# A change to a kernel

A Trainium2 kernel in raw Bass. Each change is traced through the code before it is run; then its result is given, and at the end why.

## The inputs

From the reference program:

~~~python
D_MODEL = 1024
BATCH = 1
SEQ = 512
DEPTH = 1
HG_HEADS = 4
HG_KDIM = 128
HG_VDIM = 128
HG_WIDTH = HG_HEADS * HG_VDIM
HG_FDIM = HG_HEADS * HG_KDIM
HG_CHUNK = 64
ATT_HEADS = 4
ATT_HEAD_DIM = 128
ATT_WIDTH = ATT_HEADS * ATT_HEAD_DIM
IDX_HEADS = 8
IDX_DIM = 64
INDEX_TOPK_MAX = 256
QUERY_BLOCK = 128
D_MIX = HG_WIDTH + ATT_WIDTH
ROPE_THETA = 500000.0
ROPE_FRACTION = 4
D_FF = -(-8 * D_MODEL // (3 * 256)) * 256
N_MOD = 6
EPS = 1e-6
IN_SIZES = (HG_FDIM, HG_FDIM, HG_WIDTH, HG_WIDTH,
            ATT_WIDTH, ATT_WIDTH, ATT_WIDTH,
            IDX_HEADS * IDX_DIM, IDX_DIM, IDX_HEADS)
D_IN = sum(IN_SIZES)
kernel_name = "hymba_hgrn2_dsa_block"
_drawn_inputs = setup_inputs
def setup_inputs(seed: int = 0) -> dict:
    key = jax.random.key(seed)
    ks = jax.random.split(key, 20)
    nrm = lambda k, shape, s: jax.random.normal(k, shape, jnp.float32) * s
    gain = lambda k, shape: 1.0 + 0.02 * jax.random.normal(k, shape, jnp.float32)
    x = nrm(ks[0], (BATCH, SEQ, D_MODEL), 1.0)
    c = nrm(ks[1], (BATCH, D_MODEL), 1.0)
    positions = (jnp.arange(SEQ, dtype=jnp.int32)[None, :]
                 + jax.random.randint(ks[2], (BATCH, 1), 0, 4096, dtype=jnp.int32))
    return {
        "x": x,
        "c": c,
        "positions": positions,
        "w_ada": nrm(ks[3], (DEPTH, D_MODEL, N_MOD * D_MODEL), 0.5 * D_MODEL ** -0.5),
        "b_ada": nrm(ks[4], (DEPTH, N_MOD * D_MODEL), 0.01),
        "norm_pre_mix": gain(ks[5], (DEPTH, D_MODEL)),
        "norm_post_mix": gain(ks[6], (DEPTH, D_MODEL)),
        "norm_pre_ffn": gain(ks[7], (DEPTH, D_MODEL)),
        "norm_post_ffn": gain(ks[8], (DEPTH, D_MODEL)),
        "w_in": nrm(ks[9], (DEPTH, D_MODEL, D_IN), D_MODEL ** -0.5),
        "hgrn_lower_bound": nrm(ks[10], (DEPTH + 1, HG_FDIM), 1.0),
        "hgrn_out_norm": gain(ks[11], (DEPTH, HG_WIDTH)),
        "idx_k_norm_w": gain(ks[12], (DEPTH, IDX_DIM)),
        "idx_k_norm_b": nrm(ks[13], (DEPTH, IDX_DIM), 0.02),
        "w_out": nrm(ks[14], (DEPTH, D_MIX, D_MODEL), D_MIX ** -0.5),
        "w_ffn_in": nrm(ks[15], (DEPTH, D_MODEL, 2 * D_FF), D_MODEL ** -0.5),
        "w_ffn_out": nrm(ks[16], (DEPTH, D_FF, D_MODEL), D_FF ** -0.5),
    }
def setup_inputs(seed=0):
    import zlib
    import numpy as np
    out = dict(_drawn_inputs(seed))
    spreads = {}
    factors = {'b_ada': 3.092,
     'norm_pre_mix': 4.832,
     'norm_post_mix': 8.0,
     'norm_pre_ffn': 22.583,
     'norm_post_ffn': 35.699,
     'hgrn_out_norm': 8.0,
     'idx_k_norm_w': 8.0,
     'idx_k_norm_b': 8.0}
    for name, (base, spread) in spreads.items():
        noise = np.random.default_rng([zlib.crc32(name.encode()), seed]).standard_normal(out[name].shape)
        drawn = base * np.exp(spread * noise) if base else spread * noise
        out[name] = __import__('jax').numpy.asarray(drawn.astype(out[name].dtype))
    for name, factor in factors.items():
        out[name] = (out[name] * factor).astype(out[name].dtype)
    return out
~~~

## The kernel

This version passes the check below. Parts that the changes do not touch are left out, as marked.

~~~python
from contextlib import ExitStack
import numpy as np
import concourse.bass as bass
from concourse import mybir
P = 128
D_MODEL = 1024
SEQ = 512
HG_HEADS = 4
ATT_HEADS = 4
HEAD = 128
IDX_HEADS = 8
IDX_DIM = 64
# ... lines 13 to 16 left out
KT = D_MODEL // P
TT = SEQ // P
# ... lines 19 to 23 left out
G_HG, G_ATT, G_OUT, G_FIN, G_FOUT = 8, 24, 36, 44, 88
# ... lines 25 to 28 left out
SUM_LOADS, SUMS = 12, 24
# ... lines 30 to 34 left out
NEG = -1e30
TAKEN = -3e38
C_BADA, C_PRE_MIX, C_PRE_FFN, C_ONORM, C_LB = 0, 48, 56, 64, 68
N_PRM = 76
def build(nc, x, c, positions, w_ada, b_ada, norm_pre_mix, norm_post_mix, norm_pre_ffn, norm_post_ffn, w_in,
# ... lines 40 to 42 left out
    ds = bass.ds
    ctx = ExitStack()
    with ctx:
# ... lines 46 to 53 left out
        mix = sb("mix", KT * SEQ)
        act = sb("act", FT * SEQ)
        res = sb("res", 5376)
        score = sb("score", 1152)
        bias = sb("bias", 1280)
        rope = sb("rope", 2048)
        adaw = sb("adaw", 4 * ADA_COLS)
        ada_rows = sb("ada_rows", ADA_COLS)
        silu_pad = sb("silu_pad", KT * 32)
# ... lines 63 to 65 left out
        ident = sb("ident", P)
        ones = sb("ones", P)
# ... lines 68 to 71 left out
        prm = sb("prm", N_PRM)
        rc = sb("rc", 4)
        knorm = sb("knorm", 2)
        mod = sb("mod", 48)
        scale_mix, scale_ffn = sb("scale_mix", KT), sb("scale_ffn", KT)
# ... lines 77 to 85 left out
        def part(t, at, n=SEQ):
            return t[:, at:at + n]
        f_, q_sig, q_raw, g_sig, g_raw, q_f, k_b, tot, i_t, i_tok, o_sq, o_rstd, o_n = (
            part(act, n * SEQ) for n in range(13))
        att_hg = act[:, 13 * SEQ:13 * SEQ + 2560]
        at_diag = att_hg.rearrange("p (c x) -> p c x", x=SEQ + P)[:, :, 0:P]
        xn = part(act, 0, TT * D_MODEL)
        xt = part(mix, 0, KT * SEQ)
# ... lines 94 to 102 stand in the diff
        xr = part(res, 0, TT * D_MODEL)
        iq = part(res, 0, 2048)
        ik, ikw, r_tmp = part(res, 2048), part(res, 2560), part(res, 3072)
        r_tmp2 = part(res, 4608)
        relu = [part(res, 3584), part(res, 4096), r_tmp, r_tmp2]
        blk = part(res, 5120, P)
        pt = part(res, 0, 2048)
        aq, ak, av, av_tok = part(res, 2048), part(res, 2560), part(res, 3072), part(res, 3584)
        p_off = [4096, 4224, 4480, 4864]
        probs = [part(res, p_off[t], P * (t + 1)) for t in range(TT)]
        gate_mix = part(score, 0, 1024)
        s_off = [None, 0, 256, 640]
        b_off = [0, 128, 384, 768]
        sc_t = [None] + [part(score, s_off[t], P * (t + 1)) for t in range(1, TT)]
        bias_t = [part(bias, b_off[t], P * (t + 1)) for t in range(TT)]
        cos_h, sin_h, cos_i, sin_i = (part(rope, n * SEQ) for n in range(4))
        sum_slot = [part(adaw, 0, 2048), part(act, 6656, 2048)]
# ... lines 120 to 123 left out
        ps = [ctx.enter_context(nc.psum_tensor(f"ps{b}", [P, SEQ], f32)) for b in range(8)]
# ... lines 125 to 132 left out
        sum_loaded, sum_used = [sem(f"sum_loaded{n}") for n in range(2)], sem("sum_used")
        mix_zero, ffn_zero, mix_bias, ffn_bias = (sem(n) for n in ("mix_zero", "ffn_zero", "mix_bias", "ffn_bias"))
        post_loaded, tail_loaded, tail_k = sem("post_loaded"), sem("tail_loaded"), sem("tail_k")
        ada_used, mod_ok, scale_ok = sem("ada_used"), sem("mod_ok"), sem("scale_ok")
        start_rows, start_cols, start_mod, start_scale = (sem(n) for n in (
            "start_rows", "start_cols", "start_mod", "start_scale"))
        ada_sum = sem("ada_sum")
        w_loaded = [sem(f"w_loaded{s}") for s in range(4)]
        hi_ok, lo_ok, group_done = sem("hi_ok"), sem("lo_ok"), sem("group_done")
# ... lines 142 to 153 left out
        top_max, top_rep, bias_ok = sem("top_max"), sem("top_rep"), sem("bias_ok")
# ... lines 155 to 158 left out
        o_mm, osq_ok, oss_mm, oln_ok, ors_ok, on_ok, hg_out = (sem(n) for n in (
            "o_mm", "osq_ok", "oss_mm", "oln_ok", "ors_ok", "on_ok", "hg_out"))
        a_raw, a_swap, a_t, a_rope, v_mm, v_ok = (sem(n) for n in ("a_raw", "a_swap", "a_t", "a_rope", "v_mm", "v_ok"))
        lg_mm, lg_ok, nm_ok, exp_ok, ri_ok, p_ok, pt_mm, pt_ok, pv_mm, att_out = (sem(n) for n in (
# ... lines 163 to 165 left out
        xs_hi, xs_ok = sem("xs_hi"), sem("xs_ok")
        ysq_ok, yln_ok, yrs_ok, yt_ok, res_ok = (sem(n) for n in ("ysq_ok", "yln_ok", "yrs_ok", "yt_ok", "res_ok"))
# ... lines 168 to 173 left out
        def _(sp):
            def wait_apart(s, value):
                sp.wait_ge(s, value)
                sp.sem_inc(sp_waits, 1)
            sp.dma_start(c_rows[:, :], c.rearrange("o (n p) -> (o n) p", p=P)).then_inc(c_loaded, 16)
            for t in range(TT):
                sp.dma_start(xr[:, t * D_MODEL:(t + 1) * D_MODEL], x[0, t * P:(t + 1) * P, :]).then_inc(x_loaded[t], 16)
# ... lines 181 to 214 left out
            for k in (4, 5):
                sp.wait_ge(lo_ok, k - 3)
# ... lines 217 to 220 left out
            for k in (6, 7):
                sp.wait_ge(lo_ok, k - 3)
                load_idx(k)
            def load_cols(src, col, n, slot):
                sp.dma_start(w_raw[slot][:, 0:KT * n].rearrange("p (k n) -> p k n", k=KT),
                             src[0].rearrange("(k p) n -> p k n", p=P)[:, :, ds(col, n)]).then_inc(w_loaded[slot], 16)
            def load_rows(src, k, slot):
                sp.dma_start(w_raw[slot][:, :], src[0][ds(k * P, P), :]).then_inc(w_loaded[slot], 16)
            hg_cols = (COL_F, COL_Q, COL_I, COL_G)
            def load_hg(h, j):
                wait_apart(lo_ok, h * 4 + (G_HG - 3 + j))
                load_cols(w_in, h * P + hg_cols[j], P, j)
            def load_att(h, j):
                wait_apart(lo_ok, h * 3 + (G_ATT - 2 + j))
                load_cols(w_in, h * P + (COL_AQ, COL_AK, COL_AV)[j], P, j)
            def load_out(k):
                sp.wait_ge(lo_ok, G_OUT - 2 + min(k, 2) if k < 4 else G_OUT - 3 + k)
                load_rows(w_out, k, k % 4)
            w_ada_k = w_ada[0].rearrange("(k p) n -> p k n", p=P)
            def load_sum(n):
                col = (2, 3, 4)[n // 4] * D_MODEL
                if n == 0:
                    sp.wait_ge(ada_used, START_ADA)
                elif n == 1:
                    sp.wait_ge(o_mm, HG_HEADS)
                else:
                    sp.wait_ge(sum_used, 2 * n - 2)
                sp.dma_start(sum_slot[n % 2].rearrange("p (k n) -> p k n", k=2),
                             w_ada_k[:, 2 * (n % 4):2 * (n % 4) + 2, col:col + D_MODEL]).then_inc(sum_loaded[n % 2], 16)
            def load_tail(k):
                wait_apart(sum_used, k + SUMS)
                sp.dma_start(tail_slot, w_ada[0][ds(k * P, P), 5 * D_MODEL:6 * D_MODEL]).then_inc(tail_loaded, 16)
# ... lines 253 to 263 left out
            load_sum(0)
            sp.wait_ge(mix_zero, 1)
            sp.dma_start(sum_gate_mix[0:1, :], b_ada[0:1, 2 * D_MODEL:3 * D_MODEL]).then_inc(mix_bias, 16)
            load_att(0, 0)
            load_att(0, 1)
            load_att(0, 2)
            for j in range(3):
                load_att(1, j)
            load_sum(1)
            load_att(2, 0)
            load_att(2, 1)
            load_sum(2)
# ... lines 276 to 303 stand in the diff
                for u, (tile, half) in enumerate(((0, 0), (0, 1), (1, 0), (1, 1))):
                    wait_apart(lo_ok, i * 4 + (G_FIN - 3 + u))
                    load_cols(w_ffn_in, i * 256 + (half * D_FF + tile * P), P, u)
            with sp.Fori(0, KT) as i:
                load_fin(i)
                load_tail(i)
            with sp.Fori(KT, FT // 2) as i:
                load_fin(i)
            with sp.Fori(0, FT // 4) as i:
                for u in range(4):
                    wait_apart(lo_ok, i * 4 + (G_FOUT - 3 + u))
                    load_rows(w_ffn_out, i * 4 + u, u)
            for k in range(FT // 4 * 4, FT):
                sp.wait_ge(lo_ok, G_FOUT - 3 + k)
                load_rows(w_ffn_out, k, k % 4)
            for t in range(TT):
                sp.wait_ge(res_ok, 8 + 2 * (t + 1))
                sp.dma_start(out[0, t * P:(t + 1) * P, :], xr[:, t * D_MODEL:(t + 1) * D_MODEL]).then_inc(stored, 16)
            sp.wait_ge(stored, 16 * TT)
        @block.gpsimd
        def _(pool):
# ... lines 325 to 365 left out
            pool.memset(sum_gate_mix, 0.0).then_inc(mix_zero, 1)
# ... lines 367 to 369 left out
            pool.wait_ge(att_out, ATT_HEADS)
            pool.memset(sum_gate_ffn, 0.0).then_inc(ffn_zero, 1)
        @block.scalar
        def _(sc):
# ... lines 374 to 382 left out
            def row_stats(seen, t):
                n = TT * seen + t
                if seen:
                    sc.wait_ge(res_ok, 2 * (t + 1))
# ... lines 387 to 397 left out
                sc.activation(rstd[:, t:t + 1], rstd[:, t:t + 1], ACT.Exp, scale=-0.5).then_inc(rstd_ok, 1)
            def norm_hi(shift_at, scale_cols):
                for k in range(0, KT, 2):
# ... lines 401 to 404 left out
                    sc.activation(h32[(k + 1) % 4], ps[k + 1][:, :], ACT.Identity, scale=scale_cols[:, k + 1:k + 2],
                                  bias=mod[:, shift_at + k + 1:shift_at + k + 2]).then_inc(h32_odd, 1)
# ... lines 407 to 463 left out
            sc.activation(w_tok[:, :], ps[4][:, 0:IDX_HEADS * TT], ACT.Copy,
                          scale=float(IDX_HEADS ** -0.5 * IDX_DIM ** -0.5)).then_inc(wt_ok, 1)
# ... lines 466 to 517 left out
            def att_raw(h, js=(0, 1, 2)):
                for j, dst in ((j, (aq, ak, av)[j]) for j in js):
                    sc.wait_ge(group_done, h * 3 + (G_ATT + j + 1))
                    sc.activation(dst, ps[(1, 0, 1)[j]][:, :], ACT.Copy).then_inc(a_raw, 1)
# ... lines 522 to 525 left out
            def hg_body(h, last):
# ... lines 527 to 547 left out
                sc.activation(o_rstd, ps[4][:, :], ACT.Ln, scale=1.0 / HEAD, bias=eps[:, :]).then_inc(oln_ok, 1)
                sc.wait_ge(oln_ok, h + 1)
                sc.activation(o_rstd, o_rstd, ACT.Exp, scale=-0.5).then_inc(ors_ok, 1)
# ... lines 551 to 572 left out
            hg_body(HG_HEADS - 1, True)
            def split_x_hi(k):
                tile_k = slice(k * SEQ, (k + 1) * SEQ)
                sc.activation(h_hi[:, tile_k], mix[:, tile_k], ACT.Copy).then_inc(xs_hi, 1)
            def att_body(h, last):
                if last:
                    for k in range(4):
                        split_x_hi(k)
                        if k in (1, 2):
                            split_hi(1 + k, U_OUT[1 + k], G_OUT)
                sc.wait_ge(v_mm, h + 1)
                sc.activation(av_tok, ps[6][:, :], ACT.Copy).then_inc(v_ok, 1)
# ... lines 585 to 591 stand in the diff
                    sc.activation(probs[t], probs[t], ACT.Exp, bias=nmx[:, t:t + 1], scale=float(HEAD ** -0.5),
                                  accum_out=rs[:, t:t + 1]).then_inc(exp_ok, 1)
                    if t == 1 and not last:
                        att_raw(h + 1, (0,))
                    if t >= 2:
                        put_pt(t - 2)
                if not last:
                    att_raw(h + 1, (1,))
                put_pt(2)
                put_pt(3)
                if not last:
                    att_raw(h + 1, (2,))
# ... lines 604 to 610 stand in the diff
                    sc.wait_ge(att_out, ATT_HEADS)
                split_x_hi(k)
            def y_stats(seen, t):
                if t < TT - 1:
# ... lines 615 to 629 left out
                sc.activation(rstd[:, 4 + t:5 + t], ss[:, 9 + 2 * t:10 + 2 * t], ACT.Ln, scale=1.0 / D_MODEL,
                              bias=ss[:, 4 + t:5 + t]).then_inc(yln_ok, 1)
                sc.wait_ge(yln_ok, n + 1)
                sc.activation(rstd[:, 4 + t:5 + t], rstd[:, 4 + t:5 + t], ACT.Exp, scale=-0.5).then_inc(yrs_ok, 1)
            for k in range(4, KT):
                split_hi(k % 4, U_OUT[k % 4] + 1, G_OUT + k - 3)
            for t in range(TT):
                if t == TT - 1:
                    split_hi(0, U_FIN[0], G_FIN - 3)
                y_stats(0, t)
                if t == 0:
                    continue
                row_stats(1, t - 1)
            split_hi(1, U_FIN[1], G_FIN - 2)
            row_stats(1, TT - 1)
            norm_hi(24, scale_ffn)
            with sc.Fori(0, FT // 2) as i:
                for u in range(4):
                    if u < 2:
                        split_hi(u + 2, i + U_FIN[u + 2], i * 4 + (G_FIN + u - 1))
                    else:
                        split_hi(u - 2, i + (U_FIN[u - 2] + 1), i * 4 + (G_FIN + u - 1))
# ... lines 652 to 655 left out
            with sc.Fori(0, FT // 4) as i:
# ... lines 657 to 661 left out
        def _(ve):
            V = nc.vector
            def wait_apart(s, value):
                ve.wait_ge(s, value)
                ve.sem_inc(ve_waits, 1)
            def split_lo(g, slot, n=1024):
                ve.wait_ge(hi_ok, g + 1)
                V.tensor_tensor(w_lo[slot][:, 0:n], w_raw[slot][:, 0:n], w_hi[slot][:, 0:n].bitcast(f32),
                                ALU.subtract).then_inc(lo_ok, 1)
            def split_x_lo(k):
                ve.wait_ge(xs_hi, k + 1)
                part_k = slice(k * SEQ, (k + 1) * SEQ)
                V.tensor_tensor(h_lo[:, part_k], mix[:, part_k], h_hi[:, part_k].bitcast(f32),
                                ALU.subtract).then_inc(xs_ok, 1)
# ... lines 676 to 688 left out
            def angles(kind, second_half):
                a, turns = ang[2 * kind + 1], ang[2 * kind]
                if not second_half:
                    astep(V.tensor_scalar(a, pos, rc[:, 2 * kind:2 * kind + 1], None, ALU.mult))
                    astep(V.tensor_scalar(turns, a, float(1 / two_pi), None, ALU.mult))
                    astep(V.tensor_scalar(turns, turns, float(1.5 * 2 ** 23), None, ALU.add))
                    astep(V.tensor_scalar(turns, turns, float(1.5 * 2 ** 23), None, ALU.subtract))
                    for piece in (c1, c2, c3):
                        astep(V.scalar_tensor_tensor(out=a, in0=turns, scalar=-piece, in1=a, op0=ALU.mult, op1=ALU.add))
                    return
                astep(V.tensor_scalar(turns, a, float(np.pi / 2), None, ALU.add))
                astep(V.tensor_scalar(turn_fix, turns, float(np.pi), -two_pi, ALU.is_gt, ALU.mult))
                astep(V.tensor_tensor(turns, turns, turn_fix, ALU.add))
# ... lines 702 to 718 stand in the diff
                                           op1=ALU.add).then_inc(sum_used, 1)
            def add_tail(k):
                ve.wait_ge(tail_loaded, k * 16 + 16)
                V.tensor_copy(silu_k[:, :], silu_pad[:, ds(k * 32, 1)]).then_inc(tail_k, 1)
                ve.wait_ge(tail_k, k + 1)
                ve.wait_ge(sum_used, k + SUMS)
                V.scalar_tensor_tensor(out=sum_gate_ffn, in0=tail_slot, scalar=silu_k[:, :], in1=sum_gate_ffn,
                                       op0=ALU.mult, op1=ALU.add).then_inc(sum_used, 1)
            ve.wait_ge(consts, 1)
            def norm_features(shift_at, scale_cols):
# ... lines 729 to 732 left out
                for k in range(0, KT, 2):
# ... lines 734 to 737 left out
                    V.tensor_scalar(h32[k % 4], ps[k][:, :], scale_cols[:, k:k + 1],
                                    mod[:, shift_at + k:shift_at + k + 1], ALU.mult, ALU.add).then_inc(h32_even, 1)
# ... lines 740 to 757 left out
            V.tensor_copy(prm[:, :], ps[6][:, KT:KT + N_PRM]).then_inc(prm_ok, 1)
# ... lines 759 to 766 left out
            def start_mods(pair):
                ve.wait_ge(start_cols, pair + 1)
                two = slice(2 * pair, 2 * pair + 2)
                V.tensor_tensor(mod[:, 0:16].rearrange("p (a j) -> p a j", a=2)[:, :, two],
                                ps[6][:, 0:4].rearrange("p (a j) -> p a j", a=2),
                                prm[:, 0:16].rearrange("p (a j) -> p a j", a=2)[:, :, two],
                                ALU.add).then_inc(start_mod, 1)
# ... lines 774 to 778 left out
            def feature_in(k):
                xk = xt[:, k * SEQ:(k + 1) * SEQ]
                V.tensor_scalar(xk, xk, scale_mix[:, k:k + 1], mod[:, k:k + 1], ALU.mult, ALU.add).then_inc(h32_ok, 1)
# ... lines 782 to 807 left out
            def rotate(dst, partner, cos, sin, n, t1, t2):
# ... lines 809 to 811 left out
                V.tensor_tensor(dst, t1, t2, ALU.add).then_inc(idx_ok, 1)
# ... lines 813 to 840 left out
            for t in range(1, TT):
# ... lines 842 to 855 left out
                V.tensor_tensor(sc_t[t][:, t * P:(t + 1) * P], sc_t[t][:, t * P:(t + 1) * P], bias_t[0],
                                ALU.add).then_inc(causal_ok, 1)
# ... lines 858 to 860 left out
            V.tensor_scalar(hpv[:, :, 0], hpv[:, :, 1], -1.0, 1.0, ALU.mult, ALU.add).then_inc(small, 1)
            ve.wait_ge(small, 1)
            ve.wait_ge(masks_ok, 1)
            def head_tail(h):
                V.tensor_copy(hp_out[:, :], hg_par[:, ds(h * 3 + 2, 1)]).then_inc(hp_ok, 1)
                ve.wait_ge(ors_ok, h + 1)
                V.tensor_tensor(o_n, ps[7][:, :], o_rstd, ALU.mult).then_inc(on_ok, 1)
                ve.wait_ge(on_ok, h + 1)
                ve.wait_ge(hp_ok, h * 2 + (2 if isinstance(h, int) and h == HG_HEADS - 1 else 3))
                V.scalar_tensor_tensor(out=mix[:, ds(h * SEQ, SEQ)], in0=o_n, scalar=hp_out[:, :], in1=g_w,
                                       op0=ALU.mult, op1=ALU.mult).then_inc(hg_out, 1)
                ve.wait_ge(hg_out, h + 1)
            def hg_body(h):
                def find_eight(n):
# ... lines 875 to 877 left out
                    V.max(top8[:, 8 * (t - 1):8 * t], sc_t[t]).then_inc(top_max, 1)
                def take_eight(n):
                    t = n % 3 + 1
                    wait_apart(top_max, h * 12 + (n + 1))
                    V.match_replace(out=sc_t[t], in_to_replace=top8[:, 8 * (t - 1):8 * t], in_values=sc_t[t],
                                    imm_value=TAKEN).then_inc(top_rep, 1)
                V.tensor_copy(hp[:, :], hg_par[:, ds(h * 3, 2)]).then_inc(hp_ok, 1)
                ve.wait_ge(f_sig, h + 1)
                ve.wait_ge(hp_ok, 1 if isinstance(h, int) and h == 0 else h * 2)
                V.tensor_scalar(f_w, f_, hp[:, 0:1], hp[:, 1:2], ALU.mult, ALU.add).then_inc(f_ok, 1)
# ... lines 888 to 942 left out
            hg_body(HG_HEADS - 1)
            def att_rotate(h):
                rot = slice(0, 32)
                for n, dst in enumerate((aq, ak)):
                    if n:
                        wait_apart(a_rope, h * 2 + n)
                    wait_apart(a_raw, h * 3 + (n + 1))
                    V.stream_shuffle(tot[rot, :], dst[rot, :], PARTNER_HEAD).then_inc(a_swap, 1)
                    V.tensor_tensor(f_w[rot, :], dst[rot, :], cos_h[rot, :], ALU.mult)
                    ve.wait_ge(a_swap, h * 2 + (n + 1))
                    V.tensor_tensor(tot[rot, :], tot[rot, :], sin_h[rot, :], ALU.mult).then_inc(a_t, 1)
# ... lines 954 to 1021 stand in the diff
                    n = 8 * seen + b
                    if n >= 2:
                        ve.wait_ge(res_ok, n - 1)
                    V.scalar_tensor_tensor(out=y_tmp[b % 2], in0=ps[b][:, :], scalar=rstd[:, 4 + t:5 + t],
                                           in1=gate[:, (b % 2) * SEQ:(b % 2 + 1) * SEQ], op0=ALU.mult,
                                           op1=ALU.mult).then_inc(yt_ok, 1)
                for b in (2 * t, 2 * t + 1):
# ... lines 1029 to 1038 stand in the diff
                if t == TT - 1:
                    split_lo(G_FIN, 0)
# ... lines 1041 to 1048 stand in the diff
                ve.wait_ge(silu_done[v], i + 1)
                ve.wait_ge(group_done, i * 4 + (G_FIN + 2 * v + 2))
                V.tensor_tensor(act[:, ds(i * 2 * SEQ + v * SEQ, SEQ)], silu_g[v], ps[2 * v + 1][:, :],
                                ALU.mult).then_inc(act_ok[v], 1)
            def fin_pass(i):
                for v in range(2):
                    for u in (2 * v + 2, 2 * v + 3):
                        split_lo(i * 4 + (G_FIN + u), u % 4)
                    swiglu(i, v)
            ve.wait_ge(ffn_bias, 16)
            with ve.Fori(0, KT) as i:
# ... lines 1060 to 1063 left out
            def split_act(k, slot):
# ... lines 1065 to 1069 left out
                V.tensor_copy(h_hi[:, at], act[:, ds(k * SEQ, SEQ)]).then_inc(xs_hi, 1)
                ve.wait_ge(xs_hi, k + (KT + 1))
                V.tensor_tensor(h_lo[:, at], act[:, ds(k * SEQ, SEQ)], h_hi[:, at].bitcast(f32),
                                ALU.subtract).then_inc(xs_ok, 1)
# ... lines 1074 to 1103 left out
        def _(te):
            mm = nc.tensor.matmul
# ... lines 1106 to 1115 left out
            def feature_group(g, slot, bank, rows=P, h_count=None, freeing=False):
                te.wait_ge(lo_ok, g + 1)
# ... lines 1118 to 1121 left out
            def row_tile(slot, x_slot, t, first=False, last_one=False):
                at = x_slot * SEQ + t * P
                xh, xl = h_hi[:, at:at + P], h_lo[:, at:at + P]
                for b in range(2):
                    wh, wl = (w[slot][:, b * SEQ:(b + 1) * SEQ] for w in (w_hi, w_lo))
                    for n, (a, w) in enumerate(((xh, wh), (xh, wl), (xl, wh))):
                        last = mm(ps[2 * t + b][:, :], a, w, start=(first and n == 0), stop=(last_one and n == 2))
                return last
            def row_group(g, slot, x_slot, count, first=False):
                te.wait_ge(lo_ok, g + 1)
                te.wait_ge(xs_ok, count)
# ... lines 1133 to 1135 left out
            def last_rows(g0, slots, x_slots, count):
                for t in range(TT):
                    for n in range(4):
                        if t == 0:
                            te.wait_ge(lo_ok, g0 + n + 1)
                            te.wait_ge(xs_ok, count + n + 1)
# ... lines 1142 to 1159 left out
            nc.tensor.transpose(ps[6][:, 0:KT], c_rows[:, :], ident[0:KT, 0:KT]).then_inc(c_mm, 1)
# ... lines 1161 to 1186 left out
            def idx_high(k, groups):
                slot = k % 4
                hh = h_hi[:, k * SEQ:(k + 1) * SEQ]
                for n in groups:
                    if n == IDX_ORDER[0]:
                        te.wait_ge(lo_ok, k + 1)
# ... lines 1193 to 1209 left out
            nc.tensor.transpose(ps[6][:, KT:KT + N_PRM], prm_rows[0:N_PRM, :],
                                ident[0:N_PRM, 0:N_PRM]).then_inc(prm_mm, 1)
# ... lines 1212 to 1231 left out
            def hg_project(hh, start, end):
                for j, k in ((s // KT, s % KT) for s in range(start, end)):
                    if k == 0:
                        te.wait_ge(lo_ok, hh * 4 + (G_HG + j + 1))
                        if j >= 2:
                            te.wait_ge((f_sig, q_ok)[j - 2], hh + 1)
                        elif isinstance(hh, int) and hh == 0:
# ... lines 1239 to 1242 left out
            def att_project(h, start, end):
                for j, k in ((s // KT, s % KT) for s in range(start, end)):
                    if k == 0:
                        te.wait_ge(lo_ok, h * 3 + (G_ATT + j + 1))
                        if isinstance(h, int) and h == 0:
                            te.wait_ge((i_raw, g_ok, a_raw)[j], (HG_HEADS, HG_HEADS, 1)[j])
                        elif j != 1:
# ... lines 1250 to 1261 stand in the diff
            te.wait_ge(idx_raw, 1)
            for t in range(TT):
                last = mm(ps[4][:, t * IDX_HEADS:(t + 1) * IDX_HEADS], ikw[IDX_DIM:IK_COLS, t * P:(t + 1) * P],
                          ident[IDX_DIM:IK_COLS, IDX_DIM:IK_COLS], start=True, stop=True)
            last.then_inc(wt_mm, 1)
            mm(ps[7][kd, :], ones[kd, kd], ikw[kd, :], start=True, stop=True).then_inc(ikm_mm, 1)
# ... lines 1268 to 1271 left out
            mm(ps[7][kd, :], ones[kd, kd], relu[0][kd, :], start=True, stop=True).then_inc(ikv_mm, 1)
            hg_project(0, 0, 5)
            te.wait_ge(ikn_ok, 1)
            mm(ps[7][kd, :], swap_idx[kd, kd], r_tmp[kd, :], start=True, stop=True).then_inc(idx_swap, 1)
# ... lines 1276 to 1278 left out
            mm(ps[7][:, :], dup[kd, :], r_tmp[kd, :], start=True, stop=True).then_inc(ikd_mm, 1)
# ... lines 1280 to 1296 left out
            def hg_body(h, last_head):
                def level(st):
# ... lines 1299 to 1303 left out
                    bank = ps[2 + st % 2]
# ... lines 1305 to 1345 left out
                for s in range(TT):
                    last = mm(ps[7][:, s * P:SEQ], i_tok[:, s * P:(s + 1) * P],
                              att_hg[:, s * SEQ + s * P:(s + 1) * SEQ], start=(s == 0), stop=(s == TT - 1))
                last.then_inc(o_mm, 1)
                if last_head:
                    att_project(0, 23, 24)
                else:
                    hg_project(h + 1, 31, 32)
                te.wait_ge(osq_ok, h + 1)
                mm(ps[4][:, :], ones[:, :], o_sq, start=True, stop=True).then_inc(oss_mm, 1)
# ... lines 1356 to 1439 stand in the diff
                if first:
                    te.wait_ge(lo_ok, G_FIN + 2)
                    for k in range(KT):
                        te.wait_ge(hlo_ok, KT + max(k + 1, 2))
                        feature_step(k, 0, 0)
                        feature_step(k, 1, 1)
                for u in range(2 if first else 0, 4):
                    if not first:
                        te.wait_ge(act_ok[u // 2], i)
                    feature_group(i * 4 + (G_FIN + u), u, u, freeing=last and u == 3)
            fin_pass(0, True)
            with te.Fori(1, FT // 2 - 1) as i:
# ... lines 1452 to 1458 stand in the diff
            te.wait_ge(act_ok[0], FT // 2)
            for t in (0, 2, 3, 1):
                if t == 2:
                    te.wait_ge(gate_ok, 4)
                if t == 1:
                    te.wait_ge(act_ok[1], FT // 2)
                last = row_tile(0, 0, t, True)
# ... lines 1466 to 1502 left out
~~~

## The check

Each version is built for the chip and then run in the instruction-level simulator with its race detector on. The run must end, and the outputs must be finite and agree with the reference within bounds. A version can fail by a data race, a semaphore race, a deadlock, NaN or inf, wrong values, a read of memory that it has not written, or a refusal by the build. The simulator fills memory that was never written with NaN and refuses most reads of bytes that still belong to an earlier tile.

## Change 1, to the kernel above

~~~diff
--- before.py
+++ after.py
@@ -94,9 +94,9 @@
         junk_x = part(res, 4096, 1024)
         h32 = [part(act, n) for n in (4096, 4608, 9728, 10752)]
         junk = part(act, 5120, 1024)
-        y_tmp = [part(act, 6144), part(act, 6656)]
+        y_tmp = [part(act, 4096), part(act, 4608)]
         sum_gate_mix, sum_gate_ffn = part(act, 10240, D_MODEL), part(res, 4096, D_MODEL)
-        sum_shift, sum_scale = part(act, D_MODEL, D_MODEL), part(act, 2 * D_MODEL, D_MODEL)
+        sum_shift, sum_scale = part(rope, D_MODEL, D_MODEL), part(rope, 0, D_MODEL)
         ang = [part(score, 0), part(score, SEQ), part(bias, P), part(bias, P + SEQ)]
         pos_i, pos, turn_fix = part(gate_ffn, 0), part(gate_ffn, SEQ), part(act, 10240)
         f_w, g_w = part(act, 9216), part(act, 9728)
@@ -276,28 +276,28 @@
             load_att(2, 2)
             load_sum(3)
             load_att(3, 0)
-            load_sum(4)
-            load_sum(5)
             sp.wait_ge(bias_ok, TT - 1)
             sp.dma_start(gate_mix, norm_post_mix.broadcast_to([P, D_MODEL])).then_inc(post_loaded, 16)
             sp.dma_start(gate_ffn[:, :], norm_post_ffn.broadcast_to([P, D_MODEL])).then_inc(post_loaded, 16)
             load_att(3, 1)
+            load_sum(4)
+            load_att(3, 2)
+            load_sum(5)
             load_sum(6)
-            load_att(3, 2)
+            load_out(0)
+            load_out(1)
             load_sum(7)
-            load_out(0)
+            load_out(2)
+            load_out(3)
             load_sum(8)
             load_sum(9)
-            load_out(1)
-            load_sum(10)
-            load_out(2)
-            load_sum(11)
-            load_out(3)
             for k in range(4, KT):
                 load_out(k)
             sp.wait_ge(att_out, ATT_HEADS)
             for t in range(TT):
                 sp.dma_start(xr[:, t * D_MODEL:(t + 1) * D_MODEL], x[0, t * P:(t + 1) * P, :]).then_inc(x_again, 16)
+            load_sum(10)
+            load_sum(11)
             sp.wait_ge(ffn_zero, 1)
             sp.dma_start(sum_gate_ffn[0:1, :], b_ada[0:1, 5 * D_MODEL:6 * D_MODEL]).then_inc(ffn_bias, 16)
             def load_fin(i):
@@ -585,7 +585,8 @@
                 def put_pt(t):
                     sc.wait_ge(pt_mm, h * 4 + (t + 1))
                     sc.activation(pt.rearrange("p (s t) -> p s t", s=TT)[:, 0:t + 1, t * P:(t + 1) * P],
-                                  ps[4 + t % 2][:, 0:P * (t + 1)].rearrange("p (s t) -> p s t", s=t + 1),
+                                  ps[7 - t % 2 if last else 4 + t % 2][:, 0:P * (t + 1)].rearrange(
+                                      "p (s t) -> p s t", s=t + 1),
                                   ACT.Copy).then_inc(pt_ok, 1)
                 for t in range(TT):
                     sc.wait_ge(nm_ok, h * 4 + (t + 1))
@@ -604,7 +605,7 @@
             att_body(0, False)
             with sc.Fori(1, ATT_HEADS - 1) as h:
                 att_body(h, False)
-            sc.wait_ge(att_out, ATT_HEADS - 1)
+            sc.wait_ge(hg_out, HG_HEADS)
             att_body(ATT_HEADS - 1, True)
             for k in range(4, KT):
                 if k == KT - 1:
@@ -702,17 +703,17 @@
                 astep(V.tensor_scalar(turns, turns, 3.1415925, -3.1415925, ALU.min, ALU.max))
                 astep(V.tensor_scalar(a, a, rc[:, 2 * kind + 1:2 * kind + 2], None, ALU.mult))
                 astep(V.tensor_scalar(a, a, 3.1415925, -3.1415925, ALU.min, ALU.max))
-            def add_sum(h, n):
-                ve.wait_ge(sum_loaded[n // 2 % 2], h * 32 + 16 * (n // 4 + 1))
-                w = sum_slot[n // 2 % 2][:, n % 2 * D_MODEL:(n % 2 + 1) * D_MODEL]
-                silu = silu_pad[:, n * 32:n * 32 + 1]
-                first_head = isinstance(h, int)
-                total = sum_gate_mix if first_head else act[:, ds(h * D_MODEL, D_MODEL)]
-                if n == 0 and first_head:
+            def add_sum(i):
+                ve.wait_ge(sum_loaded[i // 2 % 2], 16 * (i // 4 + 1))
+                w = sum_slot[i // 2 % 2][:, i % 2 * D_MODEL:(i % 2 + 1) * D_MODEL]
+                k = i % KT
+                silu = silu_pad[:, k * 32:k * 32 + 1]
+                total = (sum_gate_mix, sum_shift, sum_scale)[i // KT]
+                if i == 0:
                     ve.wait_ge(mix_bias, 16)
                 else:
-                    ve.wait_ge(sum_used, h * KT + n)
-                if n == 0 and not first_head:
+                    ve.wait_ge(sum_used, i)
+                if k == 0 and i:
                     V.tensor_scalar(total, w, silu, None, ALU.mult).then_inc(sum_used, 1)
                 else:
                     V.scalar_tensor_tensor(out=total, in0=w, scalar=silu, in1=total, op0=ALU.mult,
@@ -954,68 +955,62 @@
                     ve.wait_ge(a_t, h * 2 + (n + 1))
                     V.tensor_tensor(dst[rot, :], f_w[rot, :], tot[rot, :], ALU.add).then_inc(a_rope, 1)
             def att_body(h, first, last):
+                sums = ((0, 1, 2, 3), range(4, 10), range(10, 16), ())[h]
                 if first:
                     att_rotate(0)
-                if last:
-                    split_x_lo(0)
-                    split_x_lo(1)
-                split_lo(h * 3 + (G_ATT + 4), 1)
-                if first:
-                    head_tail(HG_HEADS - 1)
                     ve.wait_ge(top_rep, HG_HEADS * 12)
-                    for t in range(1, TT):
-                        V.tensor_scalar(bias_t[t], sc_t[t], TAKEN / 2, NEG, ALU.is_gt, ALU.mult).then_inc(bias_ok, 1)
-                    ve.wait_ge(bias_ok, TT - 1)
                 def normalise(t):
                     ve.wait_ge(exp_ok, h * 4 + (t + 1))
                     V.reciprocal(ri[:, t:t + 1], rs[:, t:t + 1]).then_inc(ri_ok, 1)
                     ve.wait_ge(ri_ok, h * 4 + (t + 1))
                     V.tensor_scalar(probs[t], probs[t], ri[:, t:t + 1], None, ALU.mult).then_inc(p_ok, 1)
+                if not (first or last):
+                    split_lo(h * 3 + (G_ATT + 4), 1)
                 for t in range(TT):
-                    wait_apart(lg_mm, h * 4 + (t + 1))
-                    V.tensor_tensor_reduce(out=probs[t], in0=ps[2 + t % 2][:, 0:P * (t + 1)], in1=bias_t[t], scale=1.0,
-                                           scalar=TAKEN, op0=ALU.add, op1=ALU.max,
+                    if first and t:
+                        V.tensor_scalar(bias_t[t], sc_t[t], TAKEN / 2, NEG, ALU.is_gt, ALU.mult).then_inc(bias_ok, 1)
+                        ve.wait_ge(bias_ok, t)
+                    ve.wait_ge(lg_mm, h * 4 + (t + 1))
+                    V.tensor_tensor_reduce(out=probs[t], in0=ps[(4 if last else 2) + t % 2][:, 0:P * (t + 1)],
+                                           in1=bias_t[t], scale=1.0, scalar=TAKEN, op0=ALU.add, op1=ALU.max,
                                            accum_out=mx[:, t:t + 1]).then_inc(lg_ok, 1)
                     ve.wait_ge(lg_ok, h * 4 + (t + 1))
                     V.tensor_scalar(nmx[:, t:t + 1], mx[:, t:t + 1], float(-HEAD ** -0.5), None,
                                     ALU.mult).then_inc(nm_ok, 1)
                     if t:
                         normalise(t - 1)
-                    if last and t in (1, 2):
+                    if first and t == 1:
+                        split_lo(G_ATT + 4, 1)
+                    if last and t < 3:
                         split_x_lo(t + 1)
                         split_lo(G_OUT + 1 + t, 1 + t)
                     if not last and t == 2:
-                        add_sum(h, 0)
-                        add_sum(h, 1)
-                    if not last and t == 2:
+                        add_sum(sums[0])
+                        add_sum(sums[1])
                         split_lo(h * 3 + (G_ATT + 5), 2)
                 normalise(TT - 1)
+                if first:
+                    head_tail(HG_HEADS - 1)
                 if not last:
-                    add_sum(h, 2)
-                    add_sum(h, 3)
-                if not last:
+                    add_sum(sums[2])
+                    add_sum(sums[3])
                     split_lo(h * 3 + (G_ATT + 6), 0)
                     att_rotate(h + 1)
-                    for n in range(4, KT):
-                        add_sum(h, n)
+                    for i in sums[4:]:
+                        add_sum(i)
+                if h == ATT_HEADS - 2:
+                    split_x_lo(0)
                 if last:
                     ve.wait_ge(post_loaded, 32)
                     for b in range(2):
                         ve.wait_ge(gate_mm, b + 1)
-                        V.tensor_tensor(gate_mix[:, b * SEQ:(b + 1) * SEQ], ps[2 + b][:, :],
+                        V.tensor_tensor(gate_mix[:, b * SEQ:(b + 1) * SEQ], ps[(5, 7)[b]][:, :],
                                         gate_mix[:, b * SEQ:(b + 1) * SEQ], ALU.mult).then_inc(gate_ok, 1)
-                    ve.wait_ge(ada_sum, 1)
-                    V.tensor_tensor(mod[:, 24:40], ps[6][:, 0:16], prm[:, 24:40], ALU.add).then_inc(mod_ok, 1)
                 ve.wait_ge(pv_mm, h * 4 + 4)
-                V.tensor_copy(mix[:, ds(h * SEQ + HG_HEADS * SEQ, SEQ)], ps[7][:, :]).then_inc(att_out, 1)
-            att_body(0, True, False)
-            with ve.Fori(1, ATT_HEADS - 1) as h:
-                att_body(h, False, False)
-            att_body(ATT_HEADS - 1, False, True)
-            ve.wait_ge(mod_ok, 1)
-            V.scalar_tensor_tensor(out=scale_ffn[:, :], in0=mod[:, 32:40], scalar=1.0,
-                                   in1=prm[:, C_PRE_FFN:C_PRE_FFN + KT], op0=ALU.add,
-                                   op1=ALU.mult).then_inc(scale_ok, 1)
+                V.tensor_copy(mix[:, (HG_HEADS + h) * SEQ:(HG_HEADS + h + 1) * SEQ],
+                              ps[4 if last else 7][:, :]).then_inc(att_out, 1)
+            for h in range(ATT_HEADS):
+                att_body(h, h == 0, h == ATT_HEADS - 1)
             def post_norm(seen, t, gate):
                 ve.wait_ge(yrs_ok, TT * seen + t + 1)
                 for b in (2 * t, 2 * t + 1):
@@ -1029,10 +1024,15 @@
                     ve.wait_ge(yt_ok, 8 * seen + b + 1)
                     V.tensor_tensor(xr[:, b * SEQ:(b + 1) * SEQ], xr[:, b * SEQ:(b + 1) * SEQ], y_tmp[b % 2],
                                     ALU.add).then_inc(res_ok, 1)
-            for k in range(4, KT):
+            for k in range(4, KT - 1):
                 split_x_lo(k)
             for k in range(4, KT):
+                add_sum(12 + k)
                 split_lo(G_OUT + k, k % 4)
+                if k == 4:
+                    split_x_lo(KT - 1)
+            add_sum(20)
+            add_sum(21)
             ve.wait_ge(x_again, 16 * TT)
             ve.wait_ge(gate_ok, 2)
             for t in range(TT):
@@ -1041,8 +1041,16 @@
                 post_norm(0, t, gate_mix)
                 if t:
                     norm_rows(1, t - 1)
+                if t < 2:
+                    add_sum(22 + t)
             split_lo(G_FIN + 1, 1)
+            ve.wait_ge(ada_sum, 1)
+            V.tensor_tensor(mod[:, 24:40], ps[3][:, 0:16], prm[:, 24:40], ALU.add).then_inc(mod_ok, 1)
             norm_rows(1, TT - 1)
+            ve.wait_ge(mod_ok, 1)
+            V.scalar_tensor_tensor(out=scale_ffn[:, :], in0=mod[:, 32:40], scalar=1.0,
+                                   in1=prm[:, C_PRE_FFN:C_PRE_FFN + KT], op0=ALU.add,
+                                   op1=ALU.mult).then_inc(scale_ok, 1)
             ve.wait_ge(scale_ok, 1)
             norm_features(24, scale_ffn)
             def swiglu(i, v):
@@ -1250,12 +1258,12 @@
                             te.wait_ge(a_raw, h * 3 + j // 2)
                     feature_step(k, j, 1 - j % 2)
             def gate_rows(total, bank, b):
-                mm(ps[bank + b][:, :], ones[:, :], total[:, b * SEQ:(b + 1) * SEQ], start=True,
+                mm(ps[bank][:, :], ones[:, :], total[:, b * SEQ:(b + 1) * SEQ], start=True,
                    stop=True).then_inc(gate_mm, 1)
             def ffn_sums():
                 for n in range(2 * KT):
                     total = (sum_shift, sum_scale)[n // KT]
-                    last = mm(ps[6][:, n:n + 1], total[:, n % KT * P:(n % KT + 1) * P], ones[:, 0:1], start=True,
+                    last = mm(ps[3][:, n:n + 1], total[:, n % KT * P:(n % KT + 1) * P], ones[:, 0:1], start=True,
                               stop=True)
                 last.then_inc(ada_sum, 1)
             kd = slice(0, IDX_DIM)
@@ -1356,84 +1364,115 @@
             with te.Fori(0, HG_HEADS - 1) as h:
                 hg_body(h, False)
             hg_body(HG_HEADS - 1, True)
-            def att_body(h, first, last):
-                def logits(t):
-                    if t >= 2:
-                        te.wait_ge(lg_ok, h * 4 + (t - 1))
-                    mm(ps[2 + t % 2][:, 0:P * (t + 1)], aq[:, t * P:(t + 1) * P], ak[:, 0:P * (t + 1)], start=True,
-                       stop=True).then_inc(lg_mm, 1)
+            def logits(h, t, bank):
+                if t >= 2:
+                    te.wait_ge(lg_ok, h * 4 + (t - 1))
+                mm(ps[bank][:, 0:P * (t + 1)], aq[:, t * P:(t + 1) * P], ak[:, 0:P * (t + 1)], start=True,
+                   stop=True).then_inc(lg_mm, 1)
+            def turn_v():
+                for t in range(TT):
+                    last_mm = nc.tensor.transpose(ps[6][:, t * P:(t + 1) * P], av[:, t * P:(t + 1) * P], ident[:, :])
+                last_mm.then_inc(v_mm, 1)
+            def turn_probs(h, t, bank):
+                te.wait_ge(p_ok, h * 4 + (t + 1))
+                if t >= 2:
+                    te.wait_ge(pt_ok, h * 4 + (t - 1))
+                for s in range(t + 1):
+                    last_mm = nc.tensor.transpose(ps[bank][:, s * P:(s + 1) * P], probs[t][:, s * P:(s + 1) * P],
+                                                  ident[:, :])
+                last_mm.then_inc(pt_mm, 1)
+            def values(h, t, bank):
+                te.wait_ge(pt_ok, h * 4 + (t + 1))
+                for s in range(t + 1):
+                    last_mm = mm(ps[bank][:, t * P:(t + 1) * P], av_tok[:, s * P:(s + 1) * P],
+                                 pt[:, s * SEQ + t * P:s * SEQ + (t + 1) * P], start=(s == 0), stop=(s == t))
+                last_mm.then_inc(pv_mm, 1)
+            def att_body(h, first):
                 def fill(start, end):
-                    if not last:
-                        att_project(h + 1, start, end)
-                def out_fill(k):
-                    if last:
-                        te.wait_ge(lo_ok, G_OUT + k + 1)
-                        te.wait_ge(xs_ok, k + 1)
-                        row_tile(k, k, 0, first=(k == 0))
+                    att_project(h + 1, start, end)
                 if not first:
                     te.wait_ge(v_ok, h)
                 te.wait_ge(a_raw, h * 3 + 3)
                 fill(0, 5)
-                out_fill(0)
                 te.wait_ge(a_rope, h * 2 + 2)
-                logits(0)
-                logits(1)
-                for t in range(TT):
-                    last_mm = nc.tensor.transpose(ps[6][:, t * P:(t + 1) * P], av[:, t * P:(t + 1) * P], ident[:, :])
-                last_mm.then_inc(v_mm, 1)
-                out_fill(1)
-                logits(2)
-                logits(3)
-                fill(5, 8)
+                logits(h, 0, 2)
+                logits(h, 1, 3)
+                turn_v()
+                if first:
+                    fill(5, 8)
+                logits(h, 2, 2)
+                logits(h, 3, 3)
+                if not first:
+                    fill(5, 8)
                 for t in range(TT):
                     fill(8 + 3 * t, 11 + 3 * t)
-                    if t in (1, 2):
-                        out_fill(t + 1)
                     if t == 1:
                         te.wait_ge(v_ok, h + 1)
-                    te.wait_ge(p_ok, h * 4 + (t + 1))
-                    if t >= 2:
-                        te.wait_ge(pt_ok, h * 4 + (t - 1))
-                    for s in range(t + 1):
-                        last_mm = nc.tensor.transpose(ps[4 + t % 2][:, s * P:(s + 1) * P],
-                                                      probs[t][:, s * P:(s + 1) * P], ident[:, :])
-                    last_mm.then_inc(pt_mm, 1)
+                    turn_probs(h, t, 4 + t % 2)
                 fill(20, 24)
-                if last:
-                    te.wait_ge(sum_used, SUMS)
-                    te.wait_ge(lg_ok, TT * ATT_HEADS)
-                    gate_rows(sum_gate_mix, 2, 0)
-                    gate_rows(sum_gate_mix, 2, 1)
-                    ffn_sums()
+                if first:
+                    te.wait_ge(hg_out, HG_HEADS)
                 for t in range(TT):
-                    te.wait_ge(pt_ok, h * 4 + (t + 1))
-                    for s in range(t + 1):
-                        last_mm = mm(ps[7][:, t * P:(t + 1) * P], av_tok[:, s * P:(s + 1) * P],
-                                     pt[:, s * SEQ + t * P:s * SEQ + (t + 1) * P], start=(s == 0), stop=(s == t))
-                    last_mm.then_inc(pv_mm, 1)
-            att_body(0, True, False)
+                    values(h, t, 7)
+            att_body(0, True)
             with te.Fori(1, ATT_HEADS - 1) as h:
-                att_body(h, False, False)
-            att_body(ATT_HEADS - 1, False, True)
+                att_body(h, False)
+            def out_piece(k, t):
+                if t == 0:
+                    te.wait_ge(lo_ok, G_OUT + k + 1)
+                    te.wait_ge(xs_ok, k + 1)
+                row_tile(k, k, t, first=(k == 0))
+            h = ATT_HEADS - 1
+            te.wait_ge(v_ok, h)
+            te.wait_ge(a_raw, h * 3 + 3)
+            te.wait_ge(a_rope, h * 2 + 2)
+            logits(h, 0, 4)
+            logits(h, 1, 5)
+            turn_v()
+            out_piece(0, 0)
+            out_piece(0, 1)
+            logits(h, 2, 4)
+            out_piece(1, 0)
+            logits(h, 3, 5)
+            out_piece(1, 1)
+            te.wait_ge(att_out, h)
+            turn_probs(h, 0, 7)
+            out_piece(2, 0)
+            te.wait_ge(v_ok, h + 1)
+            turn_probs(h, 1, 6)
+            out_piece(2, 1)
+            turn_probs(h, 2, 7)
+            out_piece(3, 0)
+            turn_probs(h, 3, 6)
+            gate_rows(sum_gate_mix, 5, 0)
+            out_piece(3, 1)
+            te.wait_ge(pt_ok, h * 4 + 3)
+            gate_rows(sum_gate_mix, 7, 1)
+            for t in range(TT):
+                values(h, t, 4)
             te.wait_ge(att_out, ATT_HEADS)
-            te.wait_ge(mod_ok, 1)
             te.wait_ge(gate_ok, 2)
             for k in range(4):
-                for t in range(1, TT):
+                for t in range(2, TT):
                     last = row_tile(k, k, t, first=(k == 0))
                 last.then_inc(group_done, 1)
             last_rows(G_OUT + 4, range(4), range(4, 8), 4)
+            te.wait_ge(sum_used, SUMS)
+            te.wait_ge(res_ok, 4)
+            ffn_sums()
             te.wait_ge(xn_ok, 2 * TT - 2)
-            for k in range(4):
+            for k in range(3):
                 for t in range(2):
                     transpose_tile(k, t)
             te.wait_ge(xn_ok, 2 * TT - 1)
-            for k in range(KT - 2):
-                for t in range(2 if k < 4 else 0, TT - 1):
+            early = (0, 1, 2, 4, 5)
+            for k in early:
+                for t in range(2 if k < 3 else 0, TT - 1):
                     transpose_tile(k, t)
             te.wait_ge(xn_ok, 2 * TT)
+            te.wait_ge(mod_ok, 1)
             for k in range(KT):
-                for t in range(TT - 1 if k < KT - 2 else 0, TT):
+                for t in range(TT - 1 if k in early else 0, TT):
                     last = transpose_tile(k, t)
                 last.then_inc(xt_mm, 1)
             def fin_pass(i, first, last=False):
@@ -1452,7 +1491,7 @@
                 fin_pass(i, False)
             te.wait_ge(sum_used, SUMS + KT)
             gate_rows(sum_gate_ffn, 4, 0)
-            gate_rows(sum_gate_ffn, 4, 1)
+            gate_rows(sum_gate_ffn, 5, 1)
             fin_pass(FT // 2 - 1, False, True)
             te.wait_ge(lo_ok, G_FOUT + 1)
             te.wait_ge(xs_ok, KT + 1)
~~~

### Trace

1. Hunks in order.
- `y_tmp` moves to act 4096 and 4608; `sum_shift` moves to rope 1024..2047 and `sum_scale` to rope 0..1023.
- SP reorders `load_sum`, `load_att`, `load_out`; `load_sum(10)` and `(11)` follow the `x_again` DMAs.
- ScalarE `put_pt` of the last head reads ps[7]/ps[6]; its wait becomes `hg_out`.
- `add_sum(i)` gets one index 0..23.
- VectorE attention is unrolled: `bias_t`, `head_tail`, splits and sums move; the last head uses ps[4]/ps[5], and its output comes from ps[4].
- The `mod[:, 24:40]` and `scale_ffn` writes move behind the first `post_norm` loop.
- TensorE: `gate_rows` takes a plain bank, `ffn_sums` uses ps[3], the last head is written out, and the transposes change order.

2. `y_tmp`. `xn` is act 0..4095, `junk` 5120..6143, and `sum_slot[1]` 6656..8703, which `load_sum(11)` now fills during `post_norm`. The new range 4096..5119 avoids all three. It shares bytes with `h32[0]` and `h32[1]`, written after the transposes. Those wait for `xn_ok`, raised on VectorE after the adds that read `y_tmp`. Closed.

3. rope reuse. i = 8 writes rope 1024.. (`cos_i`, `sin_i`) in head 1, after the index phase on the same queue. i = 16 writes rope 0.. (`cos_h`, `sin_h`). Sums are 0–3, 4–9, 10–15 for heads 0–2, and `att_rotate(3)` runs in head 2, so i = 16 at `add_sum(12 + k)` follows it on VectorE, behind `att_rotate`'s own waits on `a_t`. The first add of each of these two totals is `tensor_scalar`, so no stale cosine is added.

4. Can the sum loads deadlock? `load_sum(n)` waits for `sum_used` 2n-2.
- Head 0: n=1 needs only `o_mm`; i=2,3 get slot 1 at 16.
- Head 1: n=2 needs 2 and n=3 needs 4, both reached; n=4 stands behind `load_att(3, 1)`, which needs lo_ok 32, and group 31 is split at the head's start.
- Head 2: n=5 needs 8, n=6 needs 10, n=7 needs 12 and stands behind `load_out(1)` at lo_ok 35; group 34 is split before i=14.
- Tail: n=8 needs 14, n=9 needs 16, then `load_out(4)` needs 37. n=10 needs 18 after `att_out` 4; n=11 needs 20 while i=20 uses n=10.
No cycle in the printed waits.

5. Head 0. `head_tail(3)` now reads ps[7] after the softmax; `te.wait_ge(hg_out, HG_HEADS)` stands before `values` write ps[7]. Group 28 is split at t=1, before TensorE's `fill(8, 11)` needs lo_ok 29, and `logits` 2 and 3 need only `lg_ok` 1 and 2. The `gate_mix` DMA waits for bias_ok 3, after the last score read.

6. ScalarE's old wait on `att_out` 3 is gone. Is `split_x_hi(4..6)` reading mix too early? TensorE waits for `att_out` 3 before `turn_probs(h, 0, 7)`, and `put_pt(0)` waits for that `pt_mm`. `h_hi` is free because `att_raw(3, (2,))` waited for group_done 36. VectorE's `split_x_lo(0)` in head 2 needs xs_hi 1, which ScalarE gives without needing `att_out` 3. No race and no cycle.

7. Last-head banks.
- Banks 0,1 are free at a_raw 12; banks 2,3 by head 2's `p_ok`.
- ps[4]/ps[5] are free by pt_ok 12, then reused under `lg_ok`.
- ps[7] waits for att_out 3; ps[6] for v_ok 4.
- Gate row 0 in ps[5] follows p_ok 16; gate row 1 in ps[7] follows pt_ok 15; `values` in ps[4] also follow p_ok 16.
- Row tiles t=2,3 in banks 4–7 wait for `att_out` 4 and `gate_ok` 2, and `values(3)` waited for pt_ok 16, which frees ps[6].
The removed SUMS wait before `gate_rows` is covered: sums 0–7 end in head 1, and p_ok 13 comes later on VectorE.

8. `ffn_sums` in ps[3]. It waits for sum_used 24 and res_ok 4, so `post_norm(0, 1)` has read banks 2 and 3. The early transposes are k in (0, 1, 2, 4, 5); k=3 follows `te.wait_ge(mod_ok, 1)`, after VectorE has read ps[3].

9. `scale_ffn`. Who orders its write before its readers? It was formerly written right after attention, before every xn_ok of the second norm. Now VectorE does, in order: `mod` write with mod_ok 1, `norm_rows(1, TT - 1)`, wait mod_ok, the `scale_ffn` write with scale_ok 1, wait scale_ok, `norm_features`. VectorE's own read is closed by that wait.

10. ScalarE reads it too: `norm_hi(24, scale_ffn)` uses `scale=scale_cols[:, k + 1:k + 2]`. The call follows `row_stats(1, TT - 1)` with no wait between. `row_stats` depends on `res_ok`, raised before the `scale_ffn` write. The transposed bank comes from TensorE, whose last waits are xn_ok 8 and mod_ok 1. Both events precede the `scale_ffn` write on VectorE, so neither carries its completion.

11. Does something else close it? A wait on xt_mm brings only xn_ok 8 and mod_ok 1. The shift columns of `mod` are covered by mod_ok through TensorE, but the scale columns are not. Four lines of the `norm_hi` loop before this read are left out; a `scale_ok` wait there would close it, and none is printed for ScalarE. The Trainium skill's overview says engines run in parallel and synchronize only through semaphores, so the shortness of the write gives no order.

12. `gate_rows(sum_gate_ffn, 4, 0)` and `(…, 5, 1)` give the former banks 4 and 5. This is sound.

13. Weighing. Loads, sums and last-head banks close. The printed lines leave ScalarE's read of `scale_ffn` unordered with VectorE's moved write, on every schedule, because xn_ok and mod_ok come too early. The forecast is a data race reported on `scale_ffn`; the reservation is the unseen part of `norm_hi`.

Verdict before the run: it fails with a data race (chance of passing: 30 in 100).

### Result

The version failed with a data race.

~~~text
RaceCondition: Single-core race (core 0)
WRITE(res) without proper synchronization with prior op READ(res) which is PE instruction #1209, but this WRITE is only synchronized with PE instructions through #1208.
Prior Instruction I-3874 :  PE Matmult wait:S[lg_ok]>=1 out=[dt.float32@ps2_set:[[512, 128], [1, 384]]] in=[dt.float32@res_set+2560:[[5376, 128], [1, 384]], dt.float32@res_set+2304:[[5376, 128], [1, 128]]] start_tensor_calc=True stop_tensor_calc=True tile_size=(128, 128) tile_position=(0, 0)  update:S[lg_mm]++1
Current Instruction I-890 : ACT Activation wait:S[group_done]>=28 out=[dt.float32@res_set+2048:[[5376, 128], [1, 512]]] in=[dt.float32@ps1_set:[[512, 128], [1, 512]], 0, 1, 0] func=ActivationFunctionType.Copy  update:S[a_raw]++1
~~~

## Trying a fix

ScalarE's Copy writes res 2048..2559, `aq`, waiting for group_done 28: `att_raw(1, (0,))`. PE #1209, `logits(0, 2, 2)`, reads `aq` at 2304 and `ak` at 2560. The new `if first:` puts `fill(5, 8)`, which ends group 28, before logits 2 and 3; formerly it followed them. The write is thus ordered only through #1208. Exp 1 needs only the earlier logits. ScalarE must wait for lg_mm 4; later heads still fill afterwards. Waiting there keeps the new TensorE order, which moving the fill back would undo. Writes of `ak` and `av` follow later fills and are covered. Step 10 names a similar lost order: `norm_hi(24, scale_ffn)` has no printed wait for VectorE's moved `scale_ffn` write, so scale_ok is likely needed too.

~~~diff
--- before.py
+++ after.py
@@ -594,4 +594,6 @@
                                   accum_out=rs[:, t:t + 1]).then_inc(exp_ok, 1)
                     if t == 1 and not last:
+                        if isinstance(h, int):
+                            sc.wait_ge(lg_mm, h * 4 + TT)
                         att_raw(h + 1, (0,))
                     if t >= 2:
@@ -644,4 +646,5 @@
             split_hi(1, U_FIN[1], G_FIN - 2)
             row_stats(1, TT - 1)
+            sc.wait_ge(scale_ok, 1)
             norm_hi(24, scale_ffn)
             with sc.Fori(0, FT // 2) as i:
~~~

lg_mm 4 comes after all four reads of head 0's `aq`, so the overwrite is ordered. No cycle arises: `logits(0, 3, 3)` needs lg_ok 2, which ScalarE's exp 1 already implies. The scale_ok wait is reachable, since VectorE needs only `row_stats(1, TT - 1)` and `ada_sum` first. Remaining risk lies in unseen lines, such as where `tail_slot` sits relative to the rope columns that `ffn_sums` reads; the printed orders close, so passing is likelier. Chance of passing: 80 in 100.

The patched version passed the check.

The run confirms that the patched version passes in the simulator (it was not run on a chip). The `lg_mm` wait cures the fault and keeps `fill(5, 8)` in its new place; ScalarE's exp 2 of head 0, which needed only `lg_mm` 3, now stands behind `lg_mm` 4 as well. In the numbering of step 5 the fill ends group 27, whose end brings `group_done` to 28, so "ends group 28" names the count and not the group. "VectorE needs only" is too narrow: `split_lo(G_FIN + 1, 1)` also needs `hi_ok` 46, which ScalarE raises earlier. The `scale_ok` hunk rests on left-out `norm_hi` lines and is unproven alone.

## Why change 1 failed

The deciding rule is in the code, where one count doubles as a free signal, and in the Trainium skill's overview: engines synchronize only through semaphores. Before the change both logits preceded the fill, so in-order matmuls made the fill's count imply their reads. The hazard is real on a chip, though timing may hide it (not run).

The trace in hindsight. The verdict named the right outcome for a wrong cause: the race reported is on `res`, not `scale_ffn`. Step 1 never listed the moved `fill(5, 8)`, and step 5 checked head 0 for `head_tail`, splits and `lg_ok` but not who frees `aq`. Step 13's forecast, "a data race reported on `scale_ffn`", is false. Steps 10 and 11 rest partly on left-out `norm_hi` lines; the missing order is likely a second fault, but no run tested it alone, and the patched version closes it with `sc.wait_ge(scale_ok, 1)`. The pass of the patched version supports steps 4 and 7.

To carry over. When work whose completion count lets another engine overwrite a buffer is moved ahead of reads of that buffer, check that every such read is still ordered before the overwrite, through that count or through another wait that comes after the reads.
